# A change to a kernel

A Trainium2 kernel in raw Bass. Each change is traced through the code before it is run; then its result is given, and at the end why.

## The inputs

From the reference program:

~~~python
D_MODEL = 1024
BATCH = 1
SEQ = 256
DEPTH = 1
MEM_LEN = 256
GLA_HEADS = 4
GLA_DK = 64
GLA_DV = 128
GLA_RANK = 16
GLA_TAU = 16.0
GLA_CHUNK = 64
GLA_QK = GLA_HEADS * GLA_DK
GLA_V = GLA_HEADS * GLA_DV
FOX_HEADS = 4
FOX_HD = 128
FOX_W = FOX_HEADS * FOX_HD
FOX_BLOCK = 128
MEM_HEADS = 4
MEM_HD = 128
MEM_W = MEM_HEADS * MEM_HD
N_BRANCH = 3
BRANCH_W = 512
D_FF = -(-8 * D_MODEL // (3 * 256)) * 256
EPS = 1e-6
IN_SIZES = (GLA_QK, GLA_QK, GLA_V, GLA_V, GLA_RANK,
            FOX_W, FOX_W, FOX_W, FOX_HEADS,
            MEM_W,
            N_BRANCH * D_MODEL)
IN_WIDTH = sum(IN_SIZES)
IN_OFFSETS = tuple(int(o) for o in np.cumsum(IN_SIZES)[:-1])
DEPTH_2 = 2
N_MIXERS = 2
NORM_EPS = 1e-6
NEG = -1e30
D_FF_2 = 4 * D_MODEL
RET_HEADS = 4
RET_DK = D_MODEL // RET_HEADS
RET_DV = 2 * RET_DK
RET_CHUNK = 128
RET_THETA = 10000.0
RET_IN = 2 * RET_HEADS * RET_DK + 2 * RET_HEADS * RET_DV
MOBA_HEADS = 8
MOBA_DH = D_MODEL // MOBA_HEADS
MOBA_BLOCK = 256
def setup_inputs(seed=0):
    out = dict(first_inputs(seed))
    for name, value in second_inputs(seed + 1).items():
        if name != "x":
            out[name + "_2"] = value
    return out
def setup_inputs(seed=0):
    import zlib
    import numpy as np
    out = dict(_drawn_inputs(seed))
    spreads = {}
    factors = {'g_gla_out': 35.448,
     'b_fox_f': 26.056,
     'g_fox_q': 104.588,
     'g_fox_k': 107.333,
     'g_mem': 8.0,
     'g_mem_q': 8.0,
     'g_mem_k': 8.0,
     'ln_mlp_post_1_2': 21.488,
     'b_gla_a': 3.072,
     'g_ffn': 8.0,
     'ln_mix_post_0_2': 42.184,
     'ln_mlp_pre_0_2': 37.408,
     'ln_mlp_post_0_2': 40.816,
     'ln_mix_pre_1_2': 3.489,
     'ln_mix_post_1_2': 44.016,
     'ln_mix_pre_0_2': 4.31,
     'ln_mlp_pre_1_2': 8.0}
    for name, (base, spread) in spreads.items():
        noise = np.random.default_rng([zlib.crc32(name.encode()), seed]).standard_normal(out[name].shape)
        drawn = base * np.exp(spread * noise) if base else spread * noise
        out[name] = __import__('jax').numpy.asarray(drawn.astype(out[name].dtype))
    for name, factor in factors.items():
        out[name] = (out[name] * factor).astype(out[name].dtype)
    return out
~~~

## The kernel

This version passes the check below. Parts that the changes do not touch are left out, as marked.

~~~python
from contextlib import ExitStack
import numpy as np
import concourse.bass as bass
from concourse import mybir
F32 = mybir.dt.float32
F32R = mybir.dt.float32r
U32 = mybir.dt.uint32
EXP_AND_LN = 6
ALU = mybir.AluOpType
ACT = mybir.ActivationFunctionType
AX = mybir.AxisListType
P = 128
TOK = 256
D = 1024
DK = D // P
C = 512
# ... lines 17 to 22 left out
HD = 128
RING = 4
GK = 4
A_UNITS = ["mk", "mv", "mq", "gqk", "gv", "gg", "fq", "fk", "fv"]
BRANCHES = ["mem", "gla", "fox"]
# ... lines 28 to 30 left out
    def unit(name, widths):
        U[name] = len(U)
        G[name] = len(kts)
        kts.extend(widths)
# ... lines 35 to 88 left out
IN_COLS = {"gqk": 0, "gv": 512, "gg": 1024, "fq": 1552, "fk": 2064, "fv": 2576, "mq": 3092}
GATE_COL = {"gla": 3604, "fox": 3604 + D, "mem": 3604 + 2 * D}
BRANCH_ROW = {"gla": 0, "fox": 1, "mem": 2}
# ... lines 92 to 146 left out
NORMS = {key: n + 1 for n, key in enumerate(
    ("mem", "x0", "mk", "mq", "go", "fq", "fk", "x1", "x2", "ro", "x3", "x4", "x5"))}
# ... lines 149 to 166 left out
    at = 0
# ... lines 168 to 195 left out
for _n, _w in (("g_mix", 8), ("g_mem", 8), ("g_ffn", 8), ("pre0", 8), ("mpre0", 8), ("pre1", 8), ("mpre1", 8),
               ("g_gla", 4), ("g_fq", 1), ("g_fk", 1), ("g_mq", 1), ("g_mk", 1)):
# ... lines 198 to 202 left out
for _n, _w in (
    [("b_fox", 4), ("gfq_s", 1), ("gmq_s", 1), ("x2_inv", 2), ("x2_rs", 2), ("x3_inv", 2), ("x3_invs", 2), ("x5_inv", 2), ("x5_invs", 2)]
    + [(f"{k}{w}", 2) for k in ("mem", "x0", "x1", "x2", "x3", "x4", "x5", "x6") for w in ("_ss", "_var", "_rstd")]
    + [(f"{k}{w}", 8) for k in ("mk", "mq", "fq", "fk", "go", "ro") for w in ("_ss", "_var", "_rstd")]
    + [(f"{k}_{w}", n) for k in ("p2", "p3", "p4", "p5") for w, n in (("ss", 4), ("var", 2), ("rstd", 2))]
    + [("ga", 34), ("ffz", 8), ("ffa", 8), ("ffl", 8), ("lf", 8), ("nlf", 8), ("foxc", 8), ("dec", 8)]
    + [(f"{k}_{w}", 8) for k in ("ms", "fs") for w in ("nm", "sum", "rec")]
    + [(f"bs_{w}", 16) for w in ("nm", "sum", "b", "l", "rec")]
):
    SCAL[_n] = (_at, _w)
    _at += _w
NSCAL = _at
def build(nc, wstream, x_in, mem_in, cpack, gpack, wsmall, w_a2, b_a, b_fox, b_gate, post, rett, mobat, dmask, out):
    ctx = ExitStack()
    with ctx:
        KB = 1024
        BASE = 16640
        def at(name, shape, kb, dt=F32):
            return nc.alloc_sbuf_tensor_at(name, shape, dt, offset=BASE + int(kb * KB))
        raw = at("raw", [P, RING, GK, C], 0)
        Wh = at("Wh", [P, RING, GK, C], 32, F32R)
        Wl = at("Wl", [P, RING, GK, C], 64, F32R)
        x = at("x", [P, 2, D], 96)
        xT = at("xT", [P, DK, 2, TOK], 104, F32R)
        xTh, xTl = xT[:, :, 0, :], xT[:, :, 1, :]
        cst = at("cst", [P, CPACK.shape[1]], 120)
        gains = at("gains", [P, NGAIN], 124.25)
        sc = at("sc", [P, NSCAL], 124.5)
        grow = at("grow", [P, D], 127)
        R = 131
        memTh = at("memTh", [P, DK, TOK], R, F32R)
        memTl = at("memTl", [P, DK, TOK], R + 8, F32R)
        yT = {b: (at(f"yTh_{b}", [P, 4, TOK], R + 8 * n, F32R), at(f"yTl_{b}", [P, 4, TOK], R + 8 * n + 4, F32R))
              for n, b in enumerate(("mem", "fox", "gla"))}
        fox_past = at("fox_past", [P, 3, 4, P], R + 8)
        foxr = at("foxr", [8, P], R + 14)
        fox_line = nc.dram_tensor("fox_line", (8, P), F32, kind="Internal").ap()
        gla_e = at("gla_e", [P, 4, 2, 256], R + 16)
        MK = at("MK", [P, 2, C], R + 24)
        MQ = at("MQ", [P, 2, C], R + 28)
        GQK = at("GQK", [P, 2, C], R + 32)
        FQ = at("FQ", [P, 2, C], R + 24)
        FK = at("FK", [P, 2, C], R + 28)
        state = at("state", [P, 3, 2, P], R + 28)
        merged = at("merged", [P, 2, D], R + 24)
        MV = at("MV", [P, 2, C], R + 36)
        FV = at("FV", [P, 2, C], R + 40)
        GV = at("GV", [P, 2, C], R + 44)
        GG = at("GG", [P, 2, C], R + 48)
        gate = {"mem": at("gate_mem", [P, 2, C], R + 32), "gla": at("gate_gla", [P, 2, C], R + 48),
                "fox": at("gate_fox", [P, 2, C], R + 44)}
        wsm = at("wsm", [P, DK, 20], R + 40)
        wsmh = at("wsmh", [P, DK, 20], R + 40.75, F32R)
        wsml = at("wsml", [P, DK, 20], R + 41.5, F32R)
        wa2 = at("wa2", [17, 256], R + 42.25)
        gaT = at("gaT", [17, TOK], R + 48)
        narT = at("narT", [20, 2, TOK], R + 49)
# ... lines 260 to 266 stand in the diff
        gqT = at("gqT", [P, 2, TOK], R + 60)
        gkT = at("gkT", [P, 2, TOK], R + 62)
        gattn = at("gattn", [P, 2, 4, P], R + 64)
        prob = at("prob", [P, 4, 2, TOK], R + 68)
        gexp = at("gexp", [P, 2, C], R + 68)
        go = at("go", [P, 2, C], R + 72)
        mrows = at("mrows", [P, 2, D], R + 52)
        sq = at("sq", [P, 2, C], 127)
        ffTh = at("ffTh", [P, FFK, TOK], R, F32R)
        ffTl = at("ffTl", [P, FFK, TOK], R + 22, F32R)
        gu = at("gu", [P, 2, 2, C], R + 44)
        fe = at("fe", [P, 2, 2, 256], R + 52)
        fheld = at("fheld", [P, 2, 2, 4, 256], R)
        fpair = at("fpair", [P, 2, 2, 256], R + 16)
        ftmp = at("ftmp", [P, 8, TOK], R + 56)
        ftmp2 = at("ftmp2", [P, 4, TOK], R + 64)
        reo = at("reo", [P, 4, TOK], R)
        rlow = at("rlow", [P, 4, TOK], R + 4)
        rcos = at("rcos", [P, 4, TOK], R + 8)
        rsin = at("rsin", [P, 4, TOK], R + 12)
        RO = at("RO", [P, 2, 4, C], R)
        rqT = at("rqT", [P, 8, TOK], R + 16)
        rkT = at("rkT", [P, 8, TOK], R + 24)
        ryTh = at("ryTh", [P, 16, TOK], R + 16, F32R)
        RV = at("RV", [P, 4, 2, C], R + 32, F32R)
        RVl = at("RVl", [P, 4, 2, C], R + 48, F32R)
        ryTl = at("ryTl", [P, 16, TOK], R + 32, F32R)
        RG = at("RG", [P, 4, 2, C], R + 48)
        rtab = at("rtab", [P, 4, TOK], R + 64)
        rscT = at("rscT", [P, 4, 384], R + 64, F32R)
        rdm = at("rdm", [P, 4, 384], R + 70)
        rscTl = at("rscTl", [P, 4, 384], R + 70, F32R)
        rge = at("rge", [P, 2, C], 127)
        hTh = at("hTh", [P, MLPK, TOK], R, F32R)
        hTl = at("hTl", [P, MLPK, TOK], R + 32, F32R)
        held = at("held", [P, 4, 2, 2, C], R)
        htmp = at("htmp", [P, 8, TOK], R + 64)
        junk = at("junk", [P, D], R + 72)
        junk2 = at("junk2", [P, D], R + 44)
        junk3 = at("junk3", [P, C], R + 16)
        warm = at("warm", [P, C], R + 64, F32R)
        yg = at("yg", [P, 2, D], R + 64)
        ygr = at("ygr", [P, 2, D], R + 48)
        BQ = at("BQ", [P, 2, 2, C], R)
        BK = at("BK", [P, 2, 2, C], R + 8)
        byTh = at("byTh", [P, 8, TOK], R, F32R)
        byTl = at("byTl", [P, 8, TOK], R + 8, F32R)
        BV = at("BV", [P, 2, 2, C], R + 16)
        bqT = at("bqT", [P, 8, TOK], R + 24)
        bkT = at("bkT", [P, 8, TOK], R + 32)
        bprob = at("bprob", [P, 4, 2, TOK], R + 40)
# ... lines 318 to 326 left out
        def gcol(name, k=0):
            o, _ = GAIN_COLS[name]
            return gains[:, o + k:o + k + 1]
        def S(name, a=0, b=None):
            o, w = SCAL[name]
            return sc[:, o + a:o + (w if b is None else b)]
# ... lines 333 to 340 left out
        def sem(name):
            if name not in sems:
                sems[name] = ctx.enter_context(nc.semaphore(name))
            return sems[name]
# ... lines 345 to 365 left out
        SQUARED = {"p3": "x3", "p5": "x5"}
# ... lines 367 to 406 left out
        def _(pool):
# ... lines 408 to 430 left out
            power("mem", 2)
# ... lines 432 to 449 left out
            nc.gpsimd.tensor_tensor(GG[:, :, :], GG[:, :, :], gexp[:, :, :], ALU.mult).then_inc(sem("gg_silu"), 1)
# ... lines 451 to 457 left out
            nc.gpsimd.tensor_tensor(sq[:, :, :], go[:, :, :], go[:, :, :], ALU.mult).then_inc(sem("go_sq"), 1)
            power("go", 8)
            pool.wait_ge(sem("gg_silu"), 1)
            nc.gpsimd.tensor_tensor(GG[:, :, :], go[:, :, :], GG[:, :, :], ALU.mult).then_inc(sem("go_gated"), 1)
            pool.wait_ge(sem("go_gated"), 1)
            times_head(GG, "go").then_inc(sem("go_unit"), 1)
            head_norm("fq", "fq", FQ, "go")
# ... lines 465 to 471 left out
            pool.wait_ge(sem("norm_var"), NORMS["fq"])
# ... lines 473 to 538 left out
        def _(pe):
# ... lines 540 to 740 left out
            product("fq", (xTh, xTl))
# ... lines 742 to 785 left out
            product("fv", (xTh, xTl))
            def turn_mem():
                for h in range(4):
                    turn_probs("mpT", h, prob, "m_prob")
            product("gate_mem0", (xTh, xTl), before={1: turn_mem})
# ... lines 791 to 797 left out
            product("gate_gla0", (xTh, xTl))
            pe.wait_ge(sem("fq_scaled"), 1)
            wait_operand("fkT", range(2))
            for h in range(4):
                o = open_aux("fsc", h)
                nc.tensor.matmul(o[:, 0:P], fqT[:, h, 0:P], fkT[:, h, 0:P], start=True, stop=True)
                mm = nc.tensor.matmul(o[:, TOK:2 * TOK], fqT[:, h, P:TOK], fkT[:, h, :], start=True, stop=True)
                done(mm, "fsc", h)
            product("gate_fox0", (xTh, xTl))
            for h in range(4):
                turn_probs("fpT", h, prob, "f_prob", causal=True)
            wait_operand("moT", range(4))
            product("branch_mem0", yT["mem"])
            wait_drained(pe, "fv", 1)
# ... lines 812 to 815 left out
            product("branch_gla0", yT["gla"])
            wait_operand("foT", range(4))
            product("branch_fox0", yT["fox"])
            for b in BRANCHES:
                product(f"gate_{b}1", (xTh, xTl))
            product("branch_mem1", yT["mem"])
# ... lines 822 to 827 left out
            tile_by_tile([("branch_gla1", G["branch_gla1"], yT["gla"]), ("branch_fox1", G["branch_fox1"], yT["fox"])],
# ... lines 829 to 984 left out
        def _(act):
# ... lines 986 to 990 left out
            def log_part(rows):
                link(nc.scalar.activation(rows, rows, ACT.Exp, scale=-1.0))
# ... lines 993 to 996 left out
            def split(g, i=None):
# ... lines 998 to 1004 left out
                nc.scalar.activation(split_view(Wh, g), weight_view(raw, g), ACT.Copy).then_inc(hi_ready, 1)
            def unit(name, read_out=None, *urgent):
                for g in range(G[name], GEND[name] - 1):
                    split(g + RING)
                if read_out:
                    read_out()
                for step in urgent:
                    step()
                split(GEND[name] - 1 + RING)
            def rows(name, dst, key):
                def go():
                    act.wait_ge(sem("norm_rstd"), NORMS[key])
                    for t in range(2):
                        wait_unit(act, name, t)
                        nc.scalar.activation(dst(t), bank(name, t), ACT.Copy,
                                             scale=S(f"{key}_rstd", t, t + 1)).then_inc(drained["act"], 1)
                return go
            def high(name, b, dst, kts, gain=None):
                o = wait_aux(act, name, b)
                if gain is None:
                    nc.scalar.activation(dst[:, kts[0]:kts[-1] + 1, :], o[:, 0:TOK * len(kts)], ACT.Copy)\
                        .then_inc(sem(f"{name}_hi"), 1)
                    return
                for j, kt in enumerate(kts):
                    nc.scalar.activation(dst[:, kt, :], o[:, j * TOK:(j + 1) * TOK], ACT.Copy,
                                         scale=gcol(gain, kt)).then_inc(sem(f"{name}_hi"), 1)
            def high_tile(name, t, dst, gain=None):
                for b in (2 * t, 2 * t + 1):
                    o = wait_aux(act, name, b)
                    k0 = 4 * (b - 2 * t)
                    if gain is None:
                        nc.scalar.activation(dst[:, k0:k0 + 4, t * P:(t + 1) * P], o[:, :].rearrange("p (k t) -> p k t", t=P),
                                             ACT.Copy).then_inc(sem(f"{name}_hi"), 1)
                        continue
                    for j in range(4):
                        nc.scalar.activation(dst[:, k0 + j, t * P:(t + 1) * P], o[:, j * P:(j + 1) * P], ACT.Copy,
                                             scale=gcol(gain, k0 + j)).then_inc(sem(f"{name}_hi"), 1)
# ... lines 1042 to 1053 left out
            def square(scratch, src, total, signal, count, scale=1.0):
                if squared:
                    act.wait_ge(*squared.pop())
                nc.scalar.activation(scratch, src, ACT.Square, scale=scale, accum_out=total).then_inc(signal, 1)
# ... lines 1058 to 1063 left out
            def split_half(g, half):
# ... lines 1065 to 1069 left out
                nc.scalar.activation(Wh[:, g, ks, :], raw[:, g, ks, :], ACT.Copy)\
# ... lines 1071 to 1079 left out
            square_sums("mem", mrows, junk[:, :])
            act.wait_ge(sem("small_in"), 64)
            nc.scalar.activation(wsmh[:, :, :], wsm[:, :, :], ACT.Copy).then_inc(sem("wsm_hi"), 1)
# ... lines 1083 to 1086 left out
            unit("mk", rows("mk", lambda t: MK[:, t, :], "mem"))
            def narrow_rows():
                o = wait_aux(act, "small")
                free(nc.scalar.activation(narT[:, :, :], o[0:20, :], ACT.Copy), "small")
            def forget_logs():
                wait_read(act, "rows20")
                link(nc.scalar.activation(S("ffa"), S("ffz"), ACT.Abs))
                link(nc.scalar.activation(S("ffa"), S("ffa"), ACT.Exp, scale=-1.0))
                nc.scalar.activation(S("ffl"), S("ffa"), ACT.Ln, bias=1.0).then_inc(sem("ffl"), 1)
            unit("mv", narrow_rows, rows("mv", lambda t: MV[:, t, :], "mem"))
            forget_logs()
            def ga_turned():
                o = wait_aux(act, "gaT")
                free(nc.scalar.activation(gaT[:, :], o[0:17, 0:TOK], ACT.Copy), "gaT")
# ... lines 1101 to 1103 left out
            link(nc.scalar.activation(gla_e[:, 2, :, :], gla_e[:, 1, :, :], ACT.Exp, scale=-1.0))
            nc.scalar.activation(gla_e[:, 3, :, :], gla_e[:, 2, :, :], ACT.Ln, bias=1.0).then_inc(sem("gla_l"), 1)
            def mk_turned():
                for b in range(2):
                    o = wait_aux(act, "mkT", b)
                    free(nc.scalar.activation(mkT[:, 2 * b:2 * b + 2, :], o[:, :], ACT.Copy, scale=gcol("g_mk")), "mkT", b)
# ... lines 1110 to 1112 left out
            nc.scalar.activation(gla_e[:, 1, :, :], o[:, :], ACT.Exp, scale=tau)
            free(nc.scalar.activation(gla_e[:, 2, :, :], o[:, :], ACT.Exp, scale=-tau), "cum")
            o = wait_aux(act, "suf")
            free(nc.scalar.activation(gla_e[:, 3, :, :], o[:, :], ACT.Exp, scale=tau), "suf")
            o = wait_aux(act, "dec")
            free(nc.scalar.activation(S("dec"), o[:, 0:8], ACT.Exp, scale=tau), "dec")
            def mq_turned():
                act.wait_ge(sem("q_gains"), 1)
                for b in range(2):
                    o = wait_aux(act, "mqT", b)
                    free(nc.scalar.activation(mqT[:, 2 * b:2 * b + 2, :], o[:, :], ACT.Copy, scale=S("gmq_s")), "mqT", b)
                o = wait_aux(act, "foxT")
                free(nc.scalar.activation(foxr[:, :], o[0:8, 0:P], ACT.Copy, scale=-1.0), "foxT")
            unit("gv", mq_turned, rows("gv", lambda t: GV[:, t, :], "x0"))
            o = wait_aux(act, "gqT")
            free(nc.scalar.activation(gqT[:, :, :], o[:, :], ACT.Copy, scale=64.0 ** -0.5), "gqT")
            def gg_rows():
                act.wait_ge(sem("norm_rstd"), NORMS["x0"])
                for t in range(2):
                    wait_unit(act, "gg", t)
                    nc.scalar.activation(gexp[:, t, :], bank("gg", t), ACT.Abs, scale=S("x0_rstd", t, t + 1))
                    nc.scalar.activation(GG[:, t, :], bank("gg", t), ACT.Copy,
                                         scale=S("x0_rstd", t, t + 1)).then_inc(drained["act"], 1)
# ... lines 1136 to 1139 left out
            unit("fq", rows("fq", lambda t: FQ[:, t, :], "x0"))
            for t in range(2):
                o = wait_aux(act, "o", t)
                by_parity = go[:, :, :].rearrange("p t (r q c) -> p t r q c", r=2, q=2)
                free(nc.scalar.activation(by_parity[:, :, :, t, :], o[:, :].rearrange("p (t r c) -> p t r c", t=2, r=2),
                                          ACT.Copy), "o", t)
            unit("fk", rows("fk", lambda t: FK[:, t, :], "x0"))
            def exps(k, name, h, pr, src, nm, total):
                act.wait_ge(sem(f"{k}_max"), h + 1)
                for t in range(2):
                    i = nc.scalar.activation(pr[:, h % 4, t, 0:src(t).shape[1]], src(t), ACT.Exp, bias=nm(t), accum_out=total(t))
                    if name == "msc" and t == 1:
                        free(i, name, h)
                    elif name != "msc":
                        i.then_inc(sem(f"{k}_exp"), 1)
            for h in range(4):
                o = aux[AUX[("msc", h)][0]]
                exps("m", "msc", h, prob, lambda t: o[:, t * TOK:(t + 1) * TOK],
                     lambda t: S("ms_nm", 2 * h + t, 2 * h + t + 1), lambda t: S("ms_sum", 2 * h + t, 2 * h + t + 1))
            unit("fv", rows("fv", lambda t: FV[:, t, :], "x0"))
            def probs_T(name, h, dst, causal=False):
                o = wait_aux(act, name, h)
                if causal:
                    nc.scalar.activation(dst[:, h % 4, 0, :], o[:, 0:TOK], ACT.Copy)
                    i = nc.scalar.activation(dst[:, h % 4, 1, P:TOK], o[:, TOK + P:2 * TOK], ACT.Copy)
                else:
                    i = nc.scalar.activation(dst[:, h % 4, :, :], o[:, :], ACT.Copy)
                free(i, name, h)
            def gate_log(b, n, tiles=(0, 1)):
                def go():
                    k = 3 * n + BRANCHES.index(b)
                    for t in tiles:
                        o = bank(f"gate_{b}{n}", t)
                        act.wait_ge(sem("gate_z"), 2 * k + t + 1)
                        link(nc.scalar.activation(o, gate[b][:, t, :], ACT.Abs))
                        link(nc.scalar.activation(o, o, ACT.Exp, scale=-1.0))
                        nc.scalar.activation(o, o, ACT.Ln, bias=1.0).then_inc(sem("gate_log"), 1)
                return go
            def gate_sigmoid(b, n):
                wait_drained(act, f"gate_{b}{n}", 1)
                nc.scalar.activation(gate[b][:, :, :], gate[b][:, :, :], ACT.Exp).then_inc(sem("gate_rec"), 1)
            def mem_high():
                for h in range(4):
                    high("moT", h, yT["mem"][0], (h,))
            def fox_turned():
                for b in range(2):
                    o = wait_aux(act, "fkT", b)
                    free(nc.scalar.activation(fkT[:, 2 * b:2 * b + 2, :], o[:, :], ACT.Copy), "fkT", b)
                act.wait_ge(sem("q_gains"), 2)
                act.wait_ge(sem("fq_turned"), 1)
                nc.scalar.activation(fqT[:, :, :], fqT[:, :, :], ACT.Copy, scale=S("gfq_s")).then_inc(sem("fq_scaled"), 1)
            def mem_probs():
                for h in (0, 2):
# ... lines 1193 to 1202 stand in the diff
            for h in range(4):
                exps("f", "fsc", h, prob, lambda t: prob[:, h, t, 0:P * (t + 1)],
                     lambda t: S("fs_nm", 2 * h + t, 2 * h + t + 1), lambda t: S("fs_sum", 2 * h + t, 2 * h + t + 1))
# ... lines 1206 to 1212 stand in the diff
            unit("branch_mem0")
            unit("branch_gla0")
            unit("branch_fox0")
            for b in BRANCHES:
                last = BRANCHES.index(b) - 1
                unit(f"gate_{b}1", lambda: gate_sigmoid(BRANCHES[last], 1) if last >= 0 else None, gate_log(b, 1))
            gate_sigmoid("fox", 1)
            unit("branch_mem1")
            high_tile("mgT", 0, xTh)
            split(G["wout0"] + 2)
            split(G["wout0"] + 3)
            high_tile("mgT", 1, xTh)
            cross(GEND["wout1"], "x1T", "g_ffn")
            wait_drained(act, "wout1", 1)
            square_sums("x1", x, junk[:, :])
            def ff(n, between=None):
                name = f"ffn{n}"
                split(G[name] + RING)
                if between:
                    between()
                if n >= 2:
                    act.wait_ge(sem("ff_h"), n - 1)
                for t in range(2):
                    wait_unit(act, name, t)
                    o = bank(name, t)
                    nc.scalar.activation(fe[:, n % 2, t, :], o[:, 0:256], ACT.Abs,
                                         scale=S("x1_rstd", t, t + 1)).then_inc(sem("ff_abs"), 1)
                    nc.scalar.activation(gu[:, n % 2, t, :], o[:, :], ACT.Copy,
                                         scale=S("x1_rstd", t, t + 1)).then_inc(drained["act"], 1)
                act.wait_ge(sem("ff_abs"), n * 2 + 2)
                nc.scalar.activation(fe[:, n % 2, :, :], fe[:, n % 2, :, :], ACT.Exp, scale=-1.0).then_inc(sem("ff_exp"), 1)
                act.wait_ge(sem("ff_exp"), n + 1)
                nc.scalar.activation(fe[:, n % 2, :, :], fe[:, n % 2, :, :], ACT.Ln, bias=1.0).then_inc(sem("log_ready"), 1)
                split(GEND[name] - 1 + RING)
                act.wait_ge(sem("lsig_ready"), n + 2)
                nc.scalar.activation(fe[:, n % 2, :, :], fe[:, n % 2, :, :], ACT.Exp).then_inc(sem("ff_rec"), 1)
            def ff_high(k):
                act.wait_ge(sem("ff_turned"), k + 1)
                src = ftmp[:, :, :] if k < 2 else ftmp2[:, :, :]
                nc.scalar.activation(ffTh[:, 8 * k:8 * k + (8 if k < 2 else 4), :], src, ACT.Copy).then_inc(sem("ff_hi"), 1)
            act.wait_ge(sem("norm_rstd"), NORMS["x1"])
            for n in range(FFN // 256):
                ff(n, {6: lambda: ff_high(0), 10: lambda: ff_high(1)}.get(n))
            for g in range(G["ffd0"], GEND["ffd0"]):
                split(g + RING)
                if g == G["ffd0"] + 1:
                    ff_high(2)
                elif g == G["ffd0"] + 2:
                    high("ffT10", 0, ffTh, (20, 21))
            for g in range(G["ffd1"], GEND["ffd1"] - RING):
                split(g + RING)
# ... lines 1264 to 1266 left out
            def rv_high(h):
                def go():
                    act.wait_ge(sem("x2_inv"), 1)
                    for t in range(2):
                        wait_unit(act, RET_V[h], t)
                        nc.scalar.activation(RV[:, h, t, :], bank(RET_V[h], t), ACT.Copy,
                                             scale=S("x2_inv", t, t + 1)).then_inc(sem("rv_hi"), 1)
                return go
            def qk_low(k):
                for c in range(4):
# ... lines 1277 to 1282 left out
                    nc.scalar.activation(rlow[:, c, :], qk_bank(c)[:, TOK:2 * TOK], ACT.Copy).then_inc(sem("qk_low"), 1)
# ... lines 1284 to 1290 left out
            for h in range(4):
                wait_read(act, "rsc", h)
                nc.scalar.activation(rscT[:, h, :], rdm[:, h, :], ACT.Copy).then_inc(sem("rsc_hi"), 1)
            unit(RET_V[3], rv_high(3))
            def gate_rows(h):
                def go():
                    if h:
                        act.wait_ge(sem("rg_silu"), h)
                    for t in range(2):
                        wait_unit(act, f"ret{8 + h}", t)
                        o = bank(f"ret{8 + h}", t)
                        nc.scalar.activation(rge[:, t, :], o[:, :], ACT.Abs, scale=S("x2_rstd", t, t + 1))
                        nc.scalar.activation(RG[:, h, t, :], o[:, :], ACT.Copy,
                                             scale=S("x2_rstd", t, t + 1)).then_inc(drained["act"], 1)
                    if h < 3:
                        gate_log_rows(h)
                return go
# ... lines 1308 to 1310 left out
            def ret_rows(h):
                for t in range(2):
                    o = wait_aux(act, f"ro{h}", t)
                    rs = S("x2_rs", t, t + 1)
                    nc.scalar.activation(RO[:, t, h, :], o[:, :], ACT.Copy, scale=rs)
                    k, n = AUX[(f"ro{h}", t)]
                    square(junk3[:, :], o[:, :], S("ro_ss", 2 * h + t, 2 * h + t + 1), aux_free[k], n, scale=rs)
# ... lines 1318 to 1323 left out
            unit("ret8", gate_rows(0))
# ... lines 1325 to 1327 left out
            unit("ret9", gate_rows(1))
            sigmoid(rge[:, :, :], 14, sem("rg_rec"))
            unit("ret10", gate_rows(2))
            sigmoid(rge[:, :, :], 15, sem("rg_rec"))
            def ry_high(h):
                for b in range(2):
                    k, use = AUX[(f"ryT{h}", b)]
                    act.wait_ge(aux_ready[k], use)
                    nc.scalar.activation(ryTh[:, 4 * h + 2 * b:4 * h + 2 * b + 2, :], aux[k][:, :], ACT.Copy)\
                        .then_inc(sem("ryT_hi"), 1)
            unit("ret11", lambda: ry_high(0), gate_rows(3), lambda: ry_high(1), lambda: gate_log_rows(3))
# ... lines 1339 to 1344 left out
            def down_squares(p, name, n, tiles=(0, 1)):
                for t in tiles:
                    scale = D ** -0.5
                    if p in SQUARED:
                        act.wait_ge(sem("norm_rstd"), NORMS[SQUARED[p]])
                        scale = S(f"{SQUARED[p]}_invs", t, t + 1)
                    wait_unit(act, name, t)
                    square(junk[:, 0:C], bank(name, t), S(f"{p}_ss", 2 * t + n, 2 * t + n + 1), sem(f"{p}_ss"), ss_count(p, n, t),
                           scale=scale)
# ... lines 1354 to 1356 left out
            def mlp(m, xname, p, after, gain):
# ... lines 1358 to 1370 left out
                def high_pair(k):
                    act.wait_ge(sem("h_turned"), 4 * m + k + 1)
                    for n in range(2):
                        nc.scalar.activation(hTh[:, 8 * k + 4 * n:8 * k + 4 * n + 4, :], htmp[:, 4 * n:4 * n + 4, :], ACT.Copy)\
# ... lines 1375 to 1398 left out
            def bq_turned(j):
                for b in range(2):
                    o = wait_aux(act, f"bqT{j}", b)
                    free(nc.scalar.activation(bqT[:, 4 * j + 2 * b:4 * j + 2 * b + 2, :], o[:, :], ACT.Copy,
                                              scale=float(HD) ** -0.5), f"bqT{j}", b)
# ... lines 1404 to 1442 left out
        def _(dve):
# ... lines 1444 to 1454 left out
            def unit(name, read_out=None, *urgent):
                for g in range(G[name], GEND[name] - 1):
                    split(g + RING)
                if read_out:
                    read_out()
                for step in urgent:
                    step()
                split(GEND[name] - 1 + RING)
            def low(name, b, dst, hi, kts, gain=None):
# ... lines 1464 to 1470 left out
                else:
                    dve.wait_ge(sem(f"{name}_hi"), kts[-1] + 1)
                    for j, kt in enumerate(kts):
                        i = nc.vector.scalar_tensor_tensor(out=dst[:, kt, :], in0=o[:, j * TOK:(j + 1) * TOK],
                                                           scalar=gcol(gain, kt), in1=hb[:, kt, :],
# ... lines 1476 to 1479 left out
            def low_tile(name, t, dst, hi, gain=None):
                at_t = slice(t * P, (t + 1) * P)
                for b in (2 * t, 2 * t + 1):
# ... lines 1483 to 1488 left out
                    else:
                        for j in range(4):
                            i = nc.vector.scalar_tensor_tensor(out=dst[:, k0 + j, at_t], in0=aux[k][:, j * P:(j + 1) * P],
                                                               scalar=gcol(gain, k0 + j), in1=f32(hi)[:, k0 + j, at_t],
# ... lines 1493 to 1520 left out
            def turned(name, b, dst, scale=None):
                o = wait_aux(dve, name, b)
                if scale is None:
                    free(nc.vector.tensor_copy(dst, o[:, :]), name, b)
                else:
                    free(nc.vector.tensor_scalar(dst, o[:, :], scale, None, ALU.mult), name, b)
# ... lines 1527 to 1544 left out
            power_in("mem", 2, D, 2)
# ... lines 1546 to 1550 left out
            nc.vector.tensor_scalar(S("gmq_s"), gcol("g_mq"), float(HD) ** -0.5, None, ALU.mult).then_inc(sem("q_gains"), 1)
            nc.vector.scalar_tensor_tensor(out=S("gfq_s"), in0=gcol("g_fq"), scalar=float(HD) ** -0.5, in1=gcol("g_fk"),
# ... lines 1553 to 1585 left out
            unit("gqk", fox_sums)
            unit("gv")
            turned("gkT", 0, gkT[:, :, :])
            unit("gg", lambda: log_sigmoid(gexp[:, :, :], GG[:, :, :], 1))
            dve.wait_ge(sem("gattn_zero"), 1)
            mask = K("chunk_upto").bitcast(U32).unsqueeze(1).broadcast_to([P, 4, P])
            for t in range(2):
                o = wait_aux(dve, "attn", t)
                free(nc.vector.copy_predicated(gattn[:, t, :, :], mask, o[:, :].rearrange("p (h i) -> p h i", h=4)), "attn", t)
            wait_read(dve, "dec")
            o = wait_aux(dve, "cs", 0)
            nc.vector.tensor_copy(state[:, 0, :, :], o[:, 0:256]).then_inc(sem("gla_state"), 1)
            dve.wait_ge(sem("gla_state"), 1)
            for c in (1, 2):
                o = wait_aux(dve, "cs", 2 - c)
                if c == 2:
                    dve.wait_ge(sem("gla_step"), 1)
                for pr in range(2):
                    at0 = (c // 2) * 256 + pr * P
                    i = nc.vector.scalar_tensor_tensor(out=state[:, c, pr, :], in0=state[:, c - 1, pr, :],
                                                       scalar=S("dec", 4 * pr + c, 4 * pr + c + 1), in1=o[:, at0:at0 + P],
                                                       op0=ALU.mult, op1=ALU.add)
                    if pr == 1:
                        free(i, "cs", 2 - c)
                if c == 1:
                    wait_read(dve, "cs", 1)
                    nc.vector.memset(S("ffa"), 0.0).then_inc(sem("gla_step"), 1)
            unit("fq")
            head_sums("go")
            head_sums("fq")
            unit("fk")
            for h in range(4):
                o = wait_aux(dve, "msc", h)
                nc.vector.tensor_reduce(S("ms_nm", 2 * h, 2 * h + 2), o[:, :].rearrange("p (t k) -> p t k", t=2), AX.X, ALU.max,
                                        negate=True).then_inc(sem("m_max"), 1)
            def normed(k, h, pr, rec, total, widths):
                link(nc.vector.reciprocal(rec(0, 2), total(0, 2)))
                for t in range(2):
                    v = pr[:, h % 4, t, 0:widths[t]]
                    nc.vector.tensor_scalar(v, v, rec(t, t + 1), None, ALU.mult).then_inc(sem(f"{k}_prob"), 1)
            for h in range(4):
                wait_read(dve, "msc", h)
                normed("m", h, prob, lambda a, b: S("ms_rec", 2 * h + a, 2 * h + b),
                       lambda a, b: S("ms_sum", 2 * h + a, 2 * h + b), (TOK, TOK))
            head_sums("fk")
            def turn_heads(key, rows, dst, first, last):
                dve.wait_ge(sem(f"{key}_unit"), 1)
                src = rows[:, :, :].rearrange("p t (h d) -> p t h d", d=HD)
                cols = dst[:, :, :].rearrange("p h (t j) -> p t h j", j=P)
                for ab in range(first, last):
                    a, b = 32 * (ab // 4), 32 * (ab % 4)
# ... lines 1637 to 1644 stand in the diff
                    dve.wait_ge(sem(f"bias{k % 2}"), 16 * (k // 2 + 1))
                    for t in range(2):
                        wait_unit(dve, f"gate_{b}{n}", t)
                        nc.vector.scalar_tensor_tensor(out=gate[b][:, t, :], in0=bank(f"gate_{b}{n}", t),
                                                       scalar=S("x0_rstd", t, t + 1), in1=grow[:, (k % 2) * C:(k % 2 + 1) * C],
                                                       op0=ALU.mult, op1=ALU.add).then_inc(sem("gate_z"), 1)
                    for t in (0, 1) if (b, n) != ("mem", 0) else ():
                        gate_lsig(b, n, t)
                return go
            def gate_lsig(b, n, t):
                dve.wait_ge(sem("gate_log"), 2 * (3 * n + BRANCHES.index(b)) + t + 1)
                nc.vector.scalar_tensor_tensor(out=gate[b][:, t, :], in0=gate[b][:, t, :], scalar=0.0,
                                               in1=bank(f"gate_{b}{n}", t), op0=ALU.min,
                                               op1=ALU.subtract).then_inc(drained["dve"], 1)
            def branch_rows(b, n):
                def go(tiles=(0, 1)):
                    dve.wait_ge(sem("gate_rec"), 3 * n + BRANCHES.index(b) + 1)
                    for t in tiles:
                        wait_unit(dve, f"branch_{b}{n}", t)
                        m = merged[:, t, n * C:(n + 1) * C]
                        dst = m if b == "mem" else gate[b][:, t, :]
                        i = nc.vector.tensor_tensor(dst, bank(f"branch_{b}{n}", t), gate[b][:, t, :], ALU.mult)
                        i.then_inc(drained["dve"], 1)
                        if b != "mem":
                            wait_drained(dve, f"branch_{b}{n}", t)
                            if b == "fox":
                                dve.wait_ge(sem("merged"), 5 + 2 * t if n else 1 + t)
                            nc.vector.tensor_tensor(m, m, gate[b][:, t, :], ALU.add).then_inc(sem("merged"), 1)
                        if b == "mem":
                            wait_drained(dve, f"branch_{b}{n}", t)
                return go
            def mem_low():
                for h in range(4):
                    low("moT", h, yT["mem"][1], yT["mem"][0], (h,))
            def mem_probs():
# ... lines 1680 to 1694 stand in the diff
                    o = wait_aux(dve, "fsc", h)
                    nc.vector.scalar_tensor_tensor(out=prob[:, h, 0, 0:P], in0=o[:, 0:P], scalar=S("foxc", h, h + 1),
                                                   in1=fox_past[:, 0, h, :], op0=ALU.add, op1=ALU.add)
                    free(nc.vector.scalar_tensor_tensor(out=prob[:, h, 1, :].rearrange("p (s j) -> p s j", j=P),
                                                        in0=o[:, TOK:2 * TOK].rearrange("p (s j) -> p s j", j=P),
                                                        scalar=S("foxc", 4 + h, 5 + h), in1=fox_past[:, 1:3, h, :],
                                                        op0=ALU.add, op1=ALU.add), "fsc", h)
                    wait_read(dve, "fsc", h)
# ... lines 1703 to 1719 stand in the diff
            unit("branch_gla0", branch_rows("gla", 0))
            unit("branch_fox0", branch_rows("fox", 0))
            for b in BRANCHES:
                unit(f"gate_{b}1", gate_rows(b, 1))
            unit("branch_mem1", branch_rows("mem", 1))
            def last_terms(t):
                branch_rows("gla", 1)((t,))
                branch_rows("fox", 1)((t,))
            last_terms(0)
            low_tile("mgT", 0, xTl, xTh)
            split(G["wout0"] + 2)
            last_terms(1)
            split(G["wout0"] + 3)
            low_tile("mgT", 1, xTl, xTh)
            def add_rows(name, n):
                def go(tiles=(0, 1)):
                    for t in tiles:
                        wait_unit(dve, name, t)
                        v = x[:, t, n * C:(n + 1) * C]
                        nc.vector.tensor_tensor(v, bank(name, t), v, ALU.add).then_inc(drained["dve"], 1)
                return go
            def mixed(t):
                for n in range(2):
                    add_rows(f"wout{n}", n)((t,))
            cross(GEND["wout1"], "x1T", "g_ffn", mixed)
            x_stats("x1")
            def ff_turn(k, first, last):
                dve.wait_ge(sem("ff_h"), 4 * k + 4 if k < 2 else 10)
                if k == 1:
                    dve.wait_ge(sem("ff_low"), 1)
                rows, tmp = (fheld[:, k, :, :, :], ftmp) if k < 2 else (fpair[:, :, :, :], ftmp2)
                src = rows.rearrange("p t n (k j) -> p t (n k) j", j=P)
                dst = tmp[:, :, :].rearrange("p k (t j) -> p t k j", j=P)
                for ab in range(first, last):
                    a, b = 32 * (ab // 4), 32 * (ab % 4)
                    i = nc.vector.transpose(dst[b:b + 32, :, :, a:a + 32], src[a:a + 32, :, :, b:b + 32])
                if last == 16:
                    i.then_inc(sem("ff_turned"), 1)
            def ff_low(k):
                dve.wait_ge(sem("ff_hi"), k + 1)
                ks = slice(8 * k, 8 * k + (8 if k < 2 else 4))
                src = ftmp[:, :, :] if k < 2 else ftmp2[:, :, :]
                nc.vector.tensor_tensor(ffTl[:, ks, :], src, f32(ffTh)[:, ks, :], ALU.subtract).then_inc(sem("ff_low"), 1)
            def ff(n, first=None, last=None):
                name = f"ffn{n}"
                split(G[name] + RING)
                if first:
                    first()
                log_sigmoid(fe[:, n % 2, :, :], gu[:, n % 2, :, 0:256], n + 2)
                split(GEND[name] - 1 + RING)
# ... lines 1770 to 1818 left out
            def rv_low(h):
                def go():
# ... lines 1821 to 1825 left out
                return go
# ... lines 1827 to 1875 left out
            def gained(p, name, n, k):
                def go(tiles=(0, 1)):
# ... lines 1878 to 1887 left out
                return go
# ... lines 1889 to 1905 left out
            def normed_rows(p, name, k, after):
                def go(t):
# ... lines 1908 to 1910 left out
                return go
# ... lines 1912 to 2030 left out
def kernel(**inputs):
# ... lines 2032 to 2070 left out
    arrays = {
        "wstream": stream, "x": I["x"][0], "mem": I["mem"][0], "constants": CPACK, "gain_cols": gpack, "w_narrow": narrow,
# ... lines 2073 to 2083 left out
~~~

## The check

Each version is built for the chip and then run in the instruction-level simulator with its race detector on. The run must end, and the outputs must be finite and agree with the reference within bounds. A version can fail by a data race, a semaphore race, a deadlock, NaN or inf, wrong values, a read of memory that it has not written, or a refusal by the build. The simulator fills memory that was never written with NaN and refuses most reads of bytes that still belong to an earlier tile. The race detector takes semaphore waits and drains, with what follows from them, as order. Queue order serves between TensorE's matmuls and transposes, except in the row-tile case below; on another engine it does not order a compute instruction's write after an earlier compute instruction's read, whatever the distance. It also counts as data races, when nothing orders them, two engines on one PSUM bank and 32-partition quadrant, reads included; two matmuls from different row tiles of one tiling mode into one bank and quadrant; and two Pool instructions in which different Q7 cores both read or both write the same 16 partitions, the cores being counted from each operand's start partition. A wait on an engine's compute instruction covers its earlier compute instructions. Most reads of SBUF or PSUM bytes last written under another tensor's name are refused, padding included.

## Change 1, to the kernel above

~~~diff
--- before.py
+++ after.py
@@ -260,7 +260,7 @@
         mqT = at("mqT", [P, 4, TOK], R + 52)
         mkT = at("mkT", [P, 4, TOK], R + 56)
         fpT = at("fpT", [P, 4, 2, TOK], R + 52)
-        gyt = at("gyt", [P, 4, TOK], R + 52)
+        gyt = at("gyt", [P, 4, TOK], R + 60)
         fqT = at("fqT", [P, 4, TOK], R + 56)
         fkT = at("fkT", [P, 4, TOK], R + 64)
         mpT = at("mpT", [P, 4, 2, TOK], R + 60)
@@ -1193,10 +1193,6 @@
                     probs_T("mpT", h, mpT)
             unit("gate_mem0", mem_probs, mem_high, gate_log("mem", 0), fox_turned)
             def gla_high():
-                act.wait_ge(sem("go_turned"), 1)
-                for k in range(4):
-                    nc.scalar.activation(yT["gla"][0][:, k, :], gyt[:, k, :], ACT.Copy, scale=gcol("g_gla", k))\
-                        .then_inc(sem("gy_hi"), 1)
                 gate_sigmoid("mem", 0)
                 gate_log("gla", 0)()
             unit("gate_gla0", gla_high)
@@ -1206,7 +1202,12 @@
             def fox_probs():
                 for h in (0, 2):
                     probs_T("fpT", h, fpT, causal=True)
-            unit("gate_fox0", fox_probs, lambda: gate_sigmoid("gla", 0), gate_log("fox", 0))
+            def gla_parts():
+                act.wait_ge(sem("go_turned"), 1)
+                for k in range(4):
+                    nc.scalar.activation(yT["gla"][0][:, k, :], gyt[:, k, :], ACT.Copy, scale=gcol("g_gla", k))\
+                        .then_inc(sem("gy_hi"), 1)
+            unit("gate_fox0", fox_probs, gla_parts, lambda: gate_sigmoid("gla", 0), gate_log("fox", 0))
             gate_sigmoid("fox", 0)
             for h in range(4):
                 high("foT", h, yT["fox"][0], (h,))
@@ -1637,8 +1638,7 @@
                     i = nc.vector.transpose(cols[b:b + 32, :, :, a:a + 32], src[a:a + 32, :, :, b:b + 32])
                 if last == 16:
                     i.then_inc(sem(f"{key}_turned"), 1)
-            unit("fv", lambda: turn_heads("fq", FQ, fqT, 0, 8), lambda: turn_heads("go", GG, gyt, 0, 8))
-            turn_heads("go", GG, gyt, 8, 16)
+            unit("fv", lambda: turn_heads("fq", FQ, fqT, 0, 8))
             def gate_rows(b, n):
                 def go():
                     k = 3 * n + BRANCHES.index(b)
@@ -1680,15 +1680,19 @@
                 for h in (1, 3):
                     turned("mpT", h, mpT[:, h, :, :])
                 gate_rows("mem", 0)()
-            unit("gate_mem0", mem_probs, mem_low, lambda: gate_lsig("mem", 0, 0), lambda: gate_lsig("mem", 0, 1),
+            unit("gate_mem0", mem_probs, mem_low, lambda: turn_heads("go", GG, gyt, 0, 8),
+                 lambda: gate_lsig("mem", 0, 0), lambda: gate_lsig("mem", 0, 1),
                  lambda: turn_heads("fq", FQ, fqT, 8, 16))
             def gla_low():
+                turn_heads("go", GG, gyt, 8, 16)
+                dve.wait_ge(sem("go_turned"), 1)
+                gate_rows("gla", 0)()
+            def gla_parts():
                 dve.wait_ge(sem("gy_hi"), 4)
                 for k in range(4):
                     i = nc.vector.scalar_tensor_tensor(out=yT["gla"][1][:, k, :], in0=gyt[:, k, :], scalar=gcol("g_gla", k),
                                                        in1=f32(yT["gla"][0])[:, k, :], op0=ALU.mult, op1=ALU.subtract)
                 i.then_inc(sem("gy_low"), 1)
-                gate_rows("gla", 0)()
             def fox_scores():
                 dve.wait_ge(sem("fox_table"), 2)
                 for h in range(4):
@@ -1703,17 +1707,18 @@
                     nc.vector.tensor_reduce(S("fs_nm", 2 * h, 2 * h + 1), prob[:, h, 0, 0:P], AX.X, ALU.max, negate=True)
                     nc.vector.tensor_reduce(S("fs_nm", 2 * h + 1, 2 * h + 2), prob[:, h, 1, :], AX.X, ALU.max, negate=True)\
                         .then_inc(sem("f_max"), 1)
-            unit("gate_gla0", gla_low, fox_scores)
-            for h in range(4):
-                dve.wait_ge(sem("f_exp"), 2 * h + 2)
-                normed("f", h, prob, lambda a, b: S("fs_rec", 2 * h + a, 2 * h + b),
-                       lambda a, b: S("fs_sum", 2 * h + a, 2 * h + b), (P, TOK))
+            def fox_normed():
+                for h in range(4):
+                    dve.wait_ge(sem("f_exp"), 2 * h + 2)
+                    normed("f", h, prob, lambda a, b: S("fs_rec", 2 * h + a, 2 * h + b),
+                           lambda a, b: S("fs_sum", 2 * h + a, 2 * h + b), (P, TOK))
+            unit("gate_gla0", gla_low, fox_scores, fox_normed)
             def fox_probs():
                 for h in (1, 3):
                     o = wait_aux(dve, "fpT", h)
                     nc.vector.tensor_copy(fpT[:, h, 0, :], o[:, 0:TOK])
                     free(nc.vector.tensor_copy(fpT[:, h, 1, P:TOK], o[:, TOK + P:2 * TOK]), "fpT", h)
-            unit("gate_fox0", fox_probs, gate_rows("fox", 0))
+            unit("gate_fox0", fox_probs, gate_rows("fox", 0), gla_parts)
             for h in range(4):
                 low("foT", h, yT["fox"][1], yT["fox"][0], (h,))
             unit("branch_mem0", branch_rows("mem", 0))
~~~

### Trace

1. The diff, hunk by hunk.
 - `gyt` moves from R+52 to R+60; it holds 4*256*4 = 4096 bytes, so R+60 to R+64.
 - ACT `gla_high` loses the `go_turned` wait and the four `gyt` copies (`gy_hi`).
 - ACT `gate_fox0` gains `gla_parts` with that code, between `fox_probs` and `gate_sigmoid("gla", 0)`.
 - DVE `fv` loses both halves of `turn_heads("go", ...)`.
 - DVE `gate_mem0` gains go blocks 0..8 after `mem_low`. `gla_low` gains blocks 8..16 and a wait on `go_turned`; the low part of `yT["gla"]` goes to a DVE `gla_parts`.
 - `fox_normed` moves before the last split of `gate_gla0`, and DVE `gla_parts` runs last in `gate_fox0`.

2. Neighbours of the new `gyt` address. `mpT` is R+60 to R+68 (4*2*256*4 = 8192), `gqT` R+60 to 62, `gkT` R+62 to 64, `fkT` R+64 to 68, `fqT` R+56 to 60, `fpT` R+52 to 60, `ftmp` R+56 to 64. So `gyt` lies on `mpT` heads 0 and 1, on `gqT` and `gkT`, and later under `ftmp`. It no longer meets `fpT`, which ends exactly at R+60, and it does not meet `fkT`.

3. Can the transposes write `gyt` while PE still reads `mpT`? DVE order in `gate_mem0` is `mem_probs, mem_low, turn_heads("go", GG, gyt, 0, 8)`. `mem_low` runs `low("moT", h, ...)` for h = 0..3, whose result subtracts the high part. The gain-less branch of `low` is left out, but the printed branch waits on `{name}_hi`, and the high part it subtracts comes from ACT's `high("moT", h, ...)`. That runs after `wait_aux(act, "moT", b)`, that is, after the PE product for h. For h = 3 this is the last product of `mpT`, and the Trainium skill's tensor engine page says that matmuls start and complete in program order. All four heads' reads are therefore behind the DVE before block 0. ACT's writes of `mpT` heads 0 and 2 are behind it by the same chain, as are the DVE's own writes of heads 1 and 3.

4. Is anything written over `gyt` before its last read in `gate_fox0`? Between the two lie `fkT` (R+64), the fox `prob` (R+68), `fpT` (R+52 to 60), `fqT` blocks 8..16 (R+56 to 60) and the gates at R+32, R+44 and R+48. None touches R+60 to R+64. The next printed writer is `ftmp` in the feed-forward part; by then the DVE has waited on `gy_hi` for ACT's reads, and on the later PE products for its own. All 16 blocks write 32 by 32 squares covering 128 partitions and both token tiles, so every byte read was written under `gyt`.

5. `GG` must now live longer. It is R+48 to R+52, the bytes of `gate["gla"]`. Does `gate_rows("gla", 0)` overwrite `GG` before the transposes have read it? The removed chain was `go_turned`, ACT, `gy_hi`, DVE. The new code has `turn_heads("go", GG, gyt, 8, 16)`, then `dve.wait_ge(sem("go_turned"), 1)`, then `gate_rows("gla", 0)()`. The increment is on block 15, `if last == 16`, and a wait on it covers the earlier blocks, 0..7 included. Since DVE queue order would not order this write after the read, the wait is needed, and it is there. Other tensors on these bytes are `gaT` and `narT` from earlier and `RVl`, `RG`, `ygr` from much later; `gate_gla1` is later too.

6. The wait lost from `fv`. `turn_heads("go")` waited on `go_unit`; both calls still do. Does later DVE code rely on `go_unit` through the old place? `turn_heads("fq")` waits on `fq_unit`, which Pool produces in `head_norm("fq", ...)` after `times_head(GG, "go")`, so that wait covers it.

7. Readers of `gyt` on ACT. `gla_parts` waits `go_turned` at 1, which the DVE reaches in `gate_gla0`. It writes the high part of `yT["gla"]` at R+16 to R+20, old `gla_e` bytes, later than before; no printed tensor takes R+16 to R+24 in between (`fox_past` ends at R+14 and `foxr` stays in R+14 to R+16). The DVE `gla_parts` waits `gy_hi` at 4, four increments for k = 0..3, then writes the low part at R+20 to R+24 and increments `gy_low` once.

8. Does PE meet `gy_low` before it can come? The wait itself is left out, possibly among lines 812 to 815, before `product("branch_gla0", yT["gla"])`. With it there, the DVE needs for `gla_parts` only PE's `gate_fox0` and the `fpT` turns, both issued earlier by PE.

9. Gate counts. `gate_z` goes 1, 2 (mem), 3, 4 (gla), 5, 6 (fox). ACT in `gate_gla0`: `gate_sigmoid("mem", 0)` needs mem drained, done by the two `gate_lsig` calls in DVE `gate_mem0`; then `gate_log("gla", 0)` needs 3 and 4, from `gate_rows("gla", 0)`. DVE then needs `gate_log` 3 and 4. In `gate_fox0`, ACT does `fox_probs`, `gla_parts`, the gla sigmoid, then waits for 5 and 6; DVE posts 5 as its first action after `fox_probs` and waits for `gate_log` 5. DVE `gla_parts` comes after that, and ACT's `gy_hi` was posted before. `gate_rec` stays mem, gla, fox. No cycle.

10. Does `fox_normed` before the last split lock? It waits `f_exp` at 2, 4, 6, 8. ACT reaches the fox `exps` after finishing its own `gate_gla0` with `split(GEND[name] - 1 + RING)`. Take gate_gla0 as groups a, a+1: the delayed DVE split is a+5, ACT's is a+5 too. ACT's split reuses the slot of a+1, which PE has used up and whose DVE split came four groups earlier. The DVE half follows the ACT half, so ACT need not wait for it. ACT then waits `f_max` h+1, posted by `fox_scores`, which ran before `fox_normed`. The `fsc` products precede PE's `gate_fox0`, groups a+2 and a+3, already split. The split bodies are left out, but the printed order gives no cycle.

11. Does `gate_mem0` lock through `fq_turned`? ACT's `fox_turned` waits for it, after `gate_log("mem", 0)`. The DVE posts it after go blocks 0..8 and the two `gate_lsig` calls, which need only `go_unit` and `gate_log` 1 and 2. ACT issues these before `fox_turned`. Closed.

12. Operands. The transposes have one SBUF input and one SBUF output, as 32-partition blocks; the ACT copies and the `scalar_tensor_tensor` are unchanged apart from the address. `unit(name, read_out=None, *urgent)` takes the added callables, and both `gla_parts` are defined before use.

13. Weighing. The riskiest new access is the first `gyt` block over `mpT`, closed by `mem_low` through `moT_hi`; second is `gate["gla"]` over `GG`, closed by `dve.wait_ge(sem("go_turned"), 1)`. No fault was found in the printed lines. What remains is in the unseen split and `gy_low` wait. The forecast is a pass.

Verdict before the run: it passes the check (chance of passing: 88 in 100).

### Result

The version passed the check. It also gave the right result on a Trainium2 chip.

## Why change 1 passed

A near version read memory that it had not written, or went out of bounds:

~~~text
RuntimeError: Attempt to read data for sbuf tensor GG_79 (id: 36) accessed memory that's potentially conflicting with
  - gate_gla_81 (line 221, 
~~~

From that version to this one:

~~~diff
--- before.py
+++ after.py
@@ -1685,4 +1685,6 @@
                  lambda: turn_heads("fq", FQ, fqT, 8, 16))
             def gla_low():
+                turn_heads("go", GG, gyt, 8, 16)
+                dve.wait_ge(sem("go_turned"), 1)
                 gate_rows("gla", 0)()
             def gla_parts():
@@ -1711,5 +1713,5 @@
                     normed("f", h, prob, lambda a, b: S("fs_rec", 2 * h + a, 2 * h + b),
                            lambda a, b: S("fs_sum", 2 * h + a, 2 * h + b), (P, TOK))
-            unit("gate_gla0", gla_low, fox_scores, fox_normed, lambda: turn_heads("go", GG, gyt, 8, 16))
+            unit("gate_gla0", gla_low, fox_scores, fox_normed)
             def fox_probs():
                 for h in (1, 3):
~~~

The tightest place is `GG`. It starts at R + 48 and holds 2 × 512 × 4 = 4096 bytes, and `gate["gla"]` occupies exactly the same bytes. In the kernel before the change, both halves of `turn_heads("go", ...)` ran in and just after `fv`, and `gla_low` waited on `gy_hi` before `gate_rows("gla", 0)()`.

The change moves the first half into `gate_mem0` and the second into `gla_low`, so `GG` lives almost until its bytes are reused. `gla_low` now runs `turn_heads("go", GG, gyt, 8, 16)`, then `dve.wait_ge(sem("go_turned"), 1)`, and only then `gate_rows("gla", 0)()`. Block 15 posts `go_turned`, and by the check's rule the wait covers the engine's earlier blocks. It is needed because queue order on the Vector engine does not order a write after an earlier read.

The near version ran blocks 8 to 15 after `fox_scores` and `fox_normed`, when `gate_rows("gla", 0)` had already written the gate. Its message names a read of `GG_79` that conflicts with `gate_gla_81`, which fits those lines. The deciding rule comes from the check and that message: most reads of bytes last written under another tensor's name are refused, and this one was. The near version was not run on a chip as far as is shown; this version gave the right result on one.

The trace in hindsight. The forecast was right. Step 5 decided it: it places `GG` and `gate["gla"]` on the same 4096 bytes and closes the reuse with the `go_turned` wait. Step 5 is false where it says "Other tensors on these bytes are gaT and narT from earlier and RVl, RG, ygr from much later": `gu` is 2 × 2 × 512 × 4 = 8192 bytes from R + 44 to R + 52, so it lies there too, though its use comes later in the feed-forward part. The list also leaves out `hTl`, which starts at R + 32 and reaches R + 64 if `MLPK`, whose line is left out, is `D_FF_2` / 128 = 32; it too is used only later.

Steps 3, 8 and 10 rested partly on left-out lines: the gain-less branch of `low`, the `gy_low` wait and the split bodies. The pass settles, for the simulator, the reuse of `mpT` bytes by `gyt` and the absence of a deadlock from the moved `fox_normed`.

To carry over. When a transpose is moved later in a kernel with fixed addresses, find the next tensor on its source's bytes. Where one engine does both, check that the last read comes before that tensor's first write in program order, with a semaphore wait that covers the read or an explicit drain between them.
